# A change to a kernel

A Trainium2 kernel in raw Bass. Each change is traced through the code before it is run; then its result is given, and at the end why.

## The inputs

From the reference program:

~~~python
D_MODEL = 2048
BATCH = 1
SEQ = 256
DEPTH = 1
DEC_BATCH = 8
DEC_SEQ = 8
PAST_LEN = 2048
PAGE_SIZE = 128
D_MIX = 2 * D_MODEL
D_SSM = D_MIX // 2
D_CONV = D_MIX - D_SSM
SSD_HEAD_DIM = 64
SSD_HEADS = D_SSM // SSD_HEAD_DIM
SSD_GROUPS = 4
SSD_REP = SSD_HEADS // SSD_GROUPS
SSD_STATE = 128
SSD_CONV_W = 4
SSD_CHUNK = 128
D_XBC = D_SSM + 2 * SSD_GROUPS * SSD_STATE
CONF_CONV_W = 31
D_FF = 4 * D_MODEL
Z_END = D_SSM
XBC_END = Z_END + D_XBC
DT_END = XBC_END + SSD_HEADS
N_IN = DT_END + 2 * D_CONV
EPS = 1e-6
kernel_name = "hymba_ssd_conformer_sandwich_decoder_step"
_drawn_inputs = setup_inputs
def setup_inputs(seed: int = 0) -> dict:
    key = jax.random.key(seed)
    ks = jax.random.split(key, 24)
    nrm = lambda k, s, sc: jax.random.normal(k, s, jnp.float32) * sc
    dt0 = jnp.exp(jax.random.uniform(ks[8], (DEPTH, SSD_HEADS), jnp.float32) * (math.log(0.1) - math.log(0.001)) + math.log(0.001))
    dt_bias = dt0 + jnp.log(-jnp.expm1(-dt0))
    a_log = jnp.log(jax.random.uniform(ks[9], (DEPTH, SSD_HEADS), jnp.float32, 1.0, 16.0))
    return {
        "x_prompt": nrm(ks[0], (BATCH, SEQ, D_MODEL), 1.0),
        "x_sample": nrm(ks[1], (DEC_BATCH, DEC_SEQ, D_MODEL), 1.0),
        "state_ssm": nrm(ks[2], (DEPTH, DEC_BATCH, SSD_HEADS, SSD_HEAD_DIM, SSD_STATE), 0.3),
        "state_ssd_conv": nrm(ks[3], (DEPTH, DEC_BATCH, SSD_CONV_W - 1, D_XBC), 1.0),
        "state_conformer_conv": nrm(ks[4], (DEPTH, DEC_BATCH, CONF_CONV_W - 1, D_CONV), 0.5),
        "w_in": nrm(ks[5], (DEPTH, D_MODEL, N_IN), D_MODEL ** -0.5),
        "ssd_conv_w": nrm(ks[6], (DEPTH, SSD_CONV_W, D_XBC), SSD_CONV_W ** -0.5),
        "ssd_conv_b": nrm(ks[7], (DEPTH, D_XBC), 0.02),
        "dt_bias": dt_bias,
        "a_log": a_log,
        "d_skip": 1.0 + nrm(ks[10], (DEPTH, SSD_HEADS), 0.1),
        "ssd_norm_w": 1.0 + nrm(ks[11], (DEPTH, D_SSM), 0.05),
        "conf_conv_w": nrm(ks[12], (DEPTH, CONF_CONV_W, D_CONV), CONF_CONV_W ** -0.5),
        "conf_conv_b": nrm(ks[13], (DEPTH, D_CONV), 0.02),
        "conf_norm_w": 1.0 + nrm(ks[14], (DEPTH, D_CONV), 0.05),
        "conf_norm_b": nrm(ks[15], (DEPTH, D_CONV), 0.02),
        "w_out": nrm(ks[16], (DEPTH, D_MIX, D_MODEL), D_MIX ** -0.5),
        "norm_pre_mix": 1.0 + nrm(ks[17], (DEPTH, D_MODEL), 0.05),
        "norm_post_mix": 1.0 + nrm(ks[18], (DEPTH, D_MODEL), 0.05),
        "norm_pre_mlp": 1.0 + nrm(ks[19], (DEPTH, D_MODEL), 0.05),
        "norm_post_mlp": 1.0 + nrm(ks[20], (DEPTH, D_MODEL), 0.05),
        "w_up": nrm(ks[21], (DEPTH, D_MODEL, D_FF), D_MODEL ** -0.5),
        "w_down": nrm(ks[22], (DEPTH, D_FF, D_MODEL), D_FF ** -0.5),
    }
def setup_inputs(seed=0):
    import zlib
    import numpy as np
    out = dict(_drawn_inputs(seed))
    spreads = {}
    factors = {'conf_conv_b': 3.335, 'conf_norm_b': 6.93}
    for name, (base, spread) in spreads.items():
        noise = np.random.default_rng([zlib.crc32(name.encode()), seed]).standard_normal(out[name].shape)
        drawn = base * np.exp(spread * noise) if base else spread * noise
        out[name] = __import__('jax').numpy.asarray(drawn.astype(out[name].dtype))
    for name, factor in factors.items():
        out[name] = (out[name] * factor).astype(out[name].dtype)
    return out
~~~

## The kernel

This version passes the check below. Parts that the changes do not touch are left out, as marked.

~~~python
from contextlib import ExitStack
import numpy as np
import concourse.bass as bass
from concourse import mybir
F32 = mybir.dt.float32
F32R = mybir.dt.float32r
BF16 = mybir.dt.bfloat16
ALU = mybir.AluOpType
ACT = mybir.ActivationFunctionType
ds = bass.ds
P = 128
D = 2048
NT = D // P
SEQ = 256
NB, DS = 8, 8
TOK = SEQ + NB * DS
HEADS, HD, GROUPS, STATE = 32, 64, 4, 128
D_XBC = D + 2 * GROUPS * STATE
NX = D_XBC // P
# ... lines 20 to 24 left out
PEXT = HALO + SEQ
SEXT = HALO + DS
VLEN = PEXT + NB * SEXT
XPEXT = XHALO + SEQ
XSEXT = XHALO + DS
XLEN = XPEXT + NB * XSEXT
VNEW = HALO + NB * DS
XNEW = XHALO + NB * XHALO
# ... lines 33 to 44 left out
class Steps:
    def __init__(self, sem):
        self.sem, self.at, self.made = sem, 0, 0
    def inc(self, ins):
        ins.then_inc(self.sem, 1)
        self.at = self.at + 1
        self.made += 1
        return self.at
# ... lines 53 to 59 left out
def build(nc, x_prompt, x_sample, state_ssm, state_ssd_conv, state_conf, w_in, ssd_conv_w, ssd_conv_b,
# ... lines 61 to 63 left out
    with ExitStack() as ctx:
# ... lines 65 to 87 left out
        xb = place("xb", [P, NX, TOK], at=ar + NT * VLEN)
# ... lines 89 to 92 left out
        sst = place("sst", [NB * XHALO, D_XBC], at=ar + 15360)
# ... lines 94 to 101 left out
        bm = place("bm", [P, NB, P], at=sc + 1024)
        xd = place("xd", [P, 3, P], at=sc + 2048)
        xdd = place("xdd", [P, 3, P], at=sc + 2432)
        h0t = place("h0t", [P, NB, P], at=sc + 2816)
        pst = place("pst", [P, P], at=sc + 3840)
        s0s = place("s0s", [P, P], at=sc + 3968)
# ... lines 108 to 127 left out
        blk = place("blk", [P, NB])
# ... lines 129 to 135 left out
        xs = place("xs", [P, NX, NB * XHALO])
# ... lines 137 to 155 left out
        h0 = place("h0", [P, 2, NB, P], at=sm + 640)
        hout = place("hout", [P, NB, P], at=sm + 2688)
        ecb = place("ecb", [P, 192], at=sm + 3712)
        hts = place("hts", [P, P], at=sm + 3904)
        ysum = place("ysum", [P, TOK], at=sm + 4032)
        gss = place("gss", [P, GROUPS, TOK], at=sm + 4352)
# ... lines 162 to 175 left out
        ps = ctx.enter_context(nc.psum_tensor("ps", [P, 8, 512], F32))
# ... lines 177 to 183 left out
        dve_step, pool_step = sem("dve_step"), sem("pool_step")
# ... lines 185 to 211 left out
        xtile_trans, xd_ready, seg_done, exp_done, mixw_done = (
            sem("xtile_trans"), sem("xd_ready"), sem("seg_done"), sem("exp_done"),
            sem("mixw_done"))
        h0_in = [sem("h0_in0"), sem("h0_in1")]
        h0_trans, h0t_ready, pstart_done, hts_ready = (
            sem("h0_trans"), sem("h0t_ready"), sem("pstart_done"), sem("hts_ready"))
        selt_ready, cb_masked, span_done = sem("selt_ready"), sem("cb_masked"), sem("span_done")
        ecb_mm, ecb_ready, st_done, hnew_done, pst_done, y_done, y_read, g_done = (
            sem("ecb_mm"), sem("ecb_ready"), sem("st_done"), sem("hnew_done"), sem("pst_done"),
# ... lines 221 to 243 left out
        def v_sample(t, n, lo, hi):
            return vx[:, ds(t, n), PEXT:VLEN].rearrange("p n (b j) -> p n b j", b=NB)[:, :, :, lo:hi]
        def v_sample1(t, lo, hi):
            return vx[:, t, PEXT:VLEN].rearrange("p (b j) -> p b j", b=NB)[:, :, lo:hi]
        def seqs(ap):
            return ap.rearrange("p (b j) -> p b j", b=NB)
# ... lines 250 to 257 left out
        def _(sp):
            sp.dma_start(xn[0:NB * DS, 2, :], x_sample.rearrange("b s d -> (b s) d")).then_inc(x_in[2], 16)
# ... lines 260 to 337 left out
        def _(pool):
# ... lines 339 to 349 left out
            v = st.inc(pool.memset(blk[:], 1.0))
# ... lines 351 to 358 left out
            third = seqs(mtri[:, SEQ:TOK])
            v = st.inc(pool.affine_select(out=third, in_=third, compare_op=ALU.is_ge, fill=0.0, base=64,
                                          pattern=[[DS, NB], [1, DS]], channel_multiplier=-1))
            pool.wait_ge(pool_step, v)
            pool.affine_select(out=third, in_=third, compare_op=ALU.is_ge, fill=0.0, base=-64,
                               pattern=[[-DS, NB], [0, DS]], channel_multiplier=1)
            for part in range(3):
                v = st.inc(pool.affine_select(out=sel[:], in_=sel[:], compare_op=ALU.not_equal, fill=1.0,
# ... lines 367 to 369 left out
            v = st.inc(pool.affine_select(out=blk[:], in_=blk[:], compare_op=ALU.is_ge, fill=0.0, base=-64,
                                          pattern=[[-DS, NB]], channel_multiplier=1))
            pool.wait_ge(pool_step, v)
            pool.affine_select(out=blk[:], in_=blk[:], compare_op=ALU.is_ge, fill=0.0, base=64 + DS - 1,
                               pattern=[[DS, NB]], channel_multiplier=-1).then_inc(consts, 1)
# ... lines 375 to 387 left out
            def gather_v(i):
# ... lines 389 to 392 left out
                pool.tensor_copy(vst[:, :, 0:HALO], v_prompt(2 * i, 2, SEQ, PEXT))
# ... lines 394 to 396 left out
            def store_v(i):
                pool.wait_ge(vtok_ready, i + 1)
                pool.dma_start(p_cc[0, 0, :, ds(256 * i, 256)], vtok[0:HALO, :]).then_inc(vout, 16)
                pool.dma_start(s_cc[0, :, HALO - DS:HALO, ds(256 * i, 256)], vtok[HALO:VNEW, :]
                               ).then_inc(vout, 16)
            def sum_tile(j):
# ... lines 403 to 405 left out
                pool.tensor_tensor(msum[:, 0:SEQ], msum[:, 0:SEQ], vx[:, j, 0:SEQ], ALU.add)
                st.inc(pool.tensor_tensor(seqs(msum[:, SEQ:TOK]), seqs(msum[:, SEQ:TOK]),
                                          v_sample1(j, 0, DS), ALU.add))
# ... lines 409 to 434 left out
            pool.dma_start(s_cc[0, :, 0:HALO - DS, :], state_conf[0, :, DS:HALO, :]).then_inc(old_rows, 16)
# ... lines 436 to 490 left out
            def square_tile(i, j):
# ... lines 492 to 494 left out
                if j == 0:
                    st.inc(pool.tensor_tensor(gss[:, i, :], g, g, ALU.mult))
                    return
                v = st.inc(pool.tensor_tensor(sqp[:], g, g, ALU.mult))
                pool.wait_ge(pool_step, v)
                plain()
                st.inc(pool.tensor_tensor(gss[:, i, :], gss[:, i, :], sqp[:], ALU.add))
# ... lines 502 to 515 left out
            v = st.inc(pool.memset(acc2[:], 0.0))
            pool.wait_ge(pool_step, v)
            def square_pair(t0):
                plain()
                v = st.inc(pool.tensor_tensor(sq2[:], mix[:, ds(t0, 2), :], mix[:, ds(t0, 2), :], ALU.mult))
                pool.wait_ge(pool_step, v)
                plain()
                v = st.inc(pool.tensor_tensor(acc2[:], acc2[:], sq2[:], ALU.add))
# ... lines 524 to 529 left out
            pool.tensor_tensor(acc2[:, 0, :], acc2[:, 0, :], acc2[:, 1, :], ALU.add).then_inc(acc_done, 1)
            pool.wait_ge(rms_mm, 2)
            v = st.inc(pool.memset(acc2[:], 0.0))
            pool.wait_ge(pool_step, v)
            for r in range(7):
                pool.wait_ge(read_dve, 32 + r + 1)
                v = st.inc(pool.tensor_tensor(sq2[:], ya[:, 2 * r:2 * r + 2, :], ya[:, 2 * r:2 * r + 2, :],
                                              ALU.mult))
                pool.wait_ge(pool_step, v)
                v = st.inc(pool.tensor_tensor(acc2[:], acc2[:], sq2[:], ALU.add))
                pool.wait_ge(pool_step, v)
            pool.tensor_tensor(acc2[:, 0, :], acc2[:, 0, :], acc2[:, 1, :], ALU.add).then_inc(acc_done, 1)
# ... lines 542 to 545 left out
        def _(act):
# ... lines 547 to 550 left out
            def split(pair, kq, width=256):
# ... lines 552 to 554 left out
                act.activation(whi[:, kq, :, 0:width], raw[:, kq, :, 0:width], ACT.Copy).then_inc(hi_done, 1)
# ... lines 556 to 560 left out
            for r, c in enumerate((2, 0, 1)):
                n = P if c < 2 else NB * DS
# ... lines 563 to 570 left out
                if r == 0:
                    act.wait_ge(pmx_trans, 1)
                    act.activation(pmx[:], ps[:, 4, 480:480 + NT], ACT.Copy).then_inc(pmx_done, 1)
# ... lines 574 to 578 left out
            def first_halves(h):
                if h == 0:
                    act.wait_ge(raw_ready[0], 16)
                act.activation(whi[:, 0, 2 * h:2 * h + 2, :], raw[:, 0, 2 * h:2 * h + 2, :], ACT.Copy
                               ).then_inc(first_hi if h == 0 else hi_done, 1)
            def x_hi(t):
                act.activation(ahi[:, t, :], ps[:, 4 + t % 4, 0:TOK], ACT.Copy, scale=pmx[:, t:t + 1]
                               ).then_inc(ahi_done, 1)
            def x_keep(t):
                act.activation(xt0[:, t, :], ps[:, 4 + t % 4, 0:TOK], ACT.Copy).then_inc(x_copied, 1)
# ... lines 589 to 608 left out
            def conv_states(batch):
                act.wait_ge(xt_stored, 16)
                act.wait_ge(dt_mm, 1)
                for t in range(2 * batch, 2 * batch + 2):
                    act.wait_ge(cst_trans, t + 1)
                    act.activation(v_sample1(t, 0, HALO), ps[:, 7 - 3 * (t % 2), 0:NB * HALO].rearrange(
                        "p (b j) -> p b j", b=NB), ACT.Copy).then_inc(cst_done, 1)
            def xconv_states(h):
                act.wait_ge(sst_trans, h + 1)
                act.activation(xs[:, 12 * h:12 * h + 12, :], ps[:, 5, 0:288].rearrange("p (t r) -> p t r", t=12),
                               ACT.Copy).then_inc(sst_done, 1)
            def dt_part(c):
# ... lines 621 to 633 left out
                if c == 7:
                    act.wait_ge(dt_trans, 1)
                    act.activation(tcol[:], ps[:, 4, 0:288].rearrange("p (c r) -> p c r", c=3), ACT.Copy
# ... lines 637 to 642 left out
            def v_rows(i):
# ... lines 644 to 646 left out
                act.activation(vtok[:], ps[0:VNEW, 5, 0:256], ACT.Copy).then_inc(vtok_ready, 1)
            def conv_begin(j):
# ... lines 649 to 651 left out
                act.activation(vacc()[:, 0:SEQ], vx[:, j, k:k + SEQ], ACT.Identity, scale=w, bias=b)
                act.activation(seqs(vacc()[:, SEQ:TOK]), v_sample1(j, k, k + DS), ACT.Identity, scale=w,
# ... lines 654 to 679 left out
            act.activation(par[:, :, R_CONV:R_CONV + TAPS].rearrange("p t r -> p r t"),
                           ps[:, 5, 0:TAPS * NT].rearrange("p (r t) -> p r t", t=NT), ACT.Copy)
            act.activation(par[:, :, R_VEC:NROW].rearrange("p t r -> p r t"),
                           ps[:, 6, 0:P].rearrange("p (r t) -> p r t", t=NT), ACT.Copy)
            act.activation(sw[:].rearrange("p t r -> p r t"),
                           ps[:, 6, P:P + (XTAPS + 1) * NX].rearrange("p (r t) -> p r t", t=NX), ACT.Copy
                           ).then_inc(par_done, 1)
            act.wait_ge(dt_mm, 1)
            act.activation(dsum[:], ps[:, 4, 0:TOK], ACT.Copy).then_inc(dt_copied, 1)
# ... lines 689 to 692 left out
            def xbc_evac(i, p):
# ... lines 694 to 698 left out
                buf = xe[:, p, :, XPEXT:XLEN].rearrange("p n (b j) -> p n b j", b=NB)
                act.activation(buf[:, :, :, 0:XHALO],
                               xs[:, ds(4 * i + 2 * p, 2), :].rearrange("p n (b j) -> p n b j", b=NB), ACT.Copy)
                act.activation(xe[:, p, :, XHALO:XPEXT], ps[:, 2 * p:2 * p + 2, 0:SEQ], ACT.Copy)
                act.activation(buf[:, :, :, XHALO:XSEXT],
                               ps[:, 2 * p:2 * p + 2, SEQ:TOK].rearrange("p n (b j) -> p n b j", b=NB),
                               ACT.Copy).then_inc(read_act, 1)
# ... lines 706 to 711 left out
            def xbc_silu(i, p):
                act.wait_ge(xconv_done, 2 * i + p + 1)
                for n in range(2):
                    t = 4 * i + 2 * p + n
                    act.activation(xb[:, t, 0:SEQ], xacc(n)[:, 0:SEQ], ACT.Silu)
                    last = act.activation(seqs(xb[:, t, SEQ:TOK]), seqs(xacc(n)[:, XPEXT:XLEN])[:, :, 0:DS],
                                          ACT.Silu)
                last.then_inc(xb_done, 1)
            def x_rows(i):
# ... lines 721 to 723 left out
                act.activation(xtok[:], ps[0:XNEW, 5, :], ACT.Copy).then_inc(xtok_ready, 1)
# ... lines 725 to 762 left out
            def square_group(gg):
                act.wait_ge(cent_done, gg + 1)
                if gg == 3:
                    act.wait_ge(sq_added, 1)
                buf = sqb[gg if gg < 3 else 1]
                act.activation(buf[:, :, 0:SEQ], v_prompt(4 * gg, 4, 0, SEQ), ACT.Square)
                for n in range(4):
                    last = act.activation(seqs(buf[:, n, SEQ:TOK]), v_sample1(4 * gg + n, 0, DS), ACT.Square)
                last.then_inc(sq_ready, 1)
            z(0)
            with act.Fori(1, 3) as i:
                z(i)
            def conf_silu(gg):
                act.wait_ge(cn_done, gg + 1)
                for t in range(4 * gg, 4 * gg + 4):
                    w, b = par[:, t, R_NW:R_NW + 1], par[:, t, R_NB:R_NB + 1]
                    tile = cf[:, t, :]
                    last = act.activation(tile, tile, ACT.Silu, bias=b, scale=w)
                last.then_inc(silu_done, 1)
            act.wait_ge(vout, 2 * 16 * 8)
            act.wait_ge(xout, 2 * 16 * 6)
            for c in range(8):
                ahead(Q_Z, 3, c)
                if c == 2:
                    square_group(0)
                    square_group(1)
                if c == 3:
                    square_group(2)
                    square_group(3)
                    expect_root()
                if c == 5:
                    act.wait_ge(sq_used, 1)
                    root(rb[:], ps[:, 5, 0:TOK])
                if c == 6:
                    z_silu(3, 0)
            conf_silu(0)
            conf_silu(1)
            z_silu(3, 1)
            conf_silu(2)
            def load_h0(T, slot):
                act.dma_start(h0[:, slot], state_ssm[0].rearrange("b (t e) p n -> (e p) t b n", e=2)[:, T]
                              ).then_inc(h0_in[slot], 16)
            def store_h(T):
                act.wait_ge(hnew_done, T + 1)
                act.dma_start(s_ssm[0].rearrange("b (t e) p n -> (e p) t b n", e=2)[:, T], hout[:]
                              ).then_inc(hout_out, 16)
# ... lines 809 to 821 stand in the diff
                act.wait_ge(gn_mm, g + 1)
                act.activation(gss[:, g, :], ps[:, 5, 0:TOK], ACT.Copy).then_inc(gn_kept, 1)
            def gate_root(g):
                act.wait_ge(gn_kept, g + 1)
                act.activation(gss[:, g, :], gss[:, g, :], ACT.Sqrt, bias=eps[:, 0:1], scale=float(GROUPS)
                               ).then_inc(rooted, 1)
            def gate_hi(g):
                act.wait_ge(gn_done, g + 1)
                for t in range(4 * g, 4 * g + 4):
                    act.activation(ghi[:, t, :], zg[:, t, :], ACT.Copy, scale=par[:, t, R_SSD:R_SSD + 1]
                                   ).then_inc(ghi_done, 1)
            def wc(i, final=False):
                for j in range(4):
                    T = 4 * i + j
                    first = isinstance(i, int) and i == 0 and j == 0
                    ahead(Q_WC, i, 2 * j)
                    if j == 0:
                        act.wait_ge(bt_trans, i + 1)
                        act.activation(btok[:], ps[:, 4, 0:384].rearrange("p (c n) -> p c n", c=3), ACT.Copy
                                       ).then_inc(btok_ready, 1)
                    if first:
# ... lines 843 to 849 stand in the diff
                                   ).then_inc(h0t_ready, 1)
                    if not first:
                        act.wait_ge(hnew_done, T)
                    if not (final and j == 3):
                        load_h0(T + 1, (j + 1) % 2)
                    if j == 0 and i >= 2:
                        gate_hi(i - 2)
# ... lines 857 to 869 stand in the diff
                        act.activation(mix[:, ds(4 * i + 2 * p, 2), :], gemm_bank(0), ACT.Copy
                                       ).then_inc(read_act, 1)
                    if j == 1 and i >= 1:
                        gate_root(i - 1)
                    store_h(T)
            act.wait_ge(dt_ready, 1)
            act.wait_ge(xb_done, 12)
            act.wait_ge(msum_done, 1)
            load_h0(0, 0)
            act.wait_ge(cn_done, 4)
            for i in range(3):
                wc(i)
            wc(3, final=True)
            ahead(Q_WS, 0, 0)
            gate_hi(2)
            for c in range(1, 4):
                ahead(Q_WS, 0, c)
            gate_keep(3)
            gate_root(3)
            ahead(Q_WS, 0, 4)
            gate_hi(3)
            for c in range(5, 8):
                ahead(Q_WS, 0, c)
            with act.Fori(1, 4) as i:
                for c in range(8):
                    ahead(Q_WS, i, c)
            expect_root()
            ahead(Q_MLP, 0, 0)
            for n in range(2):
                act.wait_ge(mix_last, n + 1)
                act.activation(sqm[:, n, :], mix[:, NT - 2 + n, :], ACT.Square).then_inc(sqm_done, 1)
            act.wait_ge(rms_mm, 1)
            root(q1[:], ps[:, 4, 0:TOK])
            ahead(Q_MLP, 0, 1)
            def square_x1(g):
                act.activation(sqx[:, 4 * g:4 * g + 4, :], mix[:, 4 * g:4 * g + 4, :], ACT.Square
                               ).then_inc(sqx_done, 1)
            for t in range(NT):
                act.wait_ge(xp_done, t + 1)
                act.activation(ahi[:, t, :], mix[:, t, :], ACT.Copy, scale=par[:, t, R_PREMLP:R_PREMLP + 1]
                               ).then_inc(ahi_done, 1)
                if t % 4 == 3:
                    square_x1(t // 4)
# ... lines 913 to 916 left out
            def hidden(q, i, p):
# ... lines 918 to 921 left out
                act.activation(hhi[:, ds(4 * i + 2 * p, 2), :], hs[:], ACT.Copy).then_inc(hhi_done, 1)
# ... lines 923 to 927 left out
            def scaled(t):
                act.activation(yw[t // 12][:, t % 12, :], ya[:, t, :], ACT.Copy,
                               scale=par[:, t, R_POSTMLP:R_POSTMLP + 1]).then_inc(yw_done, 1)
            def keep_rows(g):
                act.wait_ge(x1_trans, g + 1)
                act.activation(yo[:, 0:2, 512 * g:512 * g + 512], ps[:, 4:6, :], ACT.Copy)
                rows, col = slice(64 * (g % 2), 64 * (g % 2) + 64), 1024 * (g // 2)
                act.activation(yo[rows, 2, col:col + 512], ps[0:64, 6, :], ACT.Copy).then_inc(x1_rows, 1)
# ... lines 936 to 948 left out
            def down(q, i, last=False):
                for c in range(8):
                    if not (last and c >= 6):
                        ahead(q_down(q), i, c)
                    if c % 4 == 3 and isinstance(q, int) and q == 0:
                        p = c // 4
                        act.wait_ge(weights_used, 4 * (q_down(q) + 2 * i + p) + 4)
                        act.activation(ya[:, ds(4 * i + 2 * p, 2), :], gemm_bank(p), ACT.Copy
# ... lines 957 to 988 left out
            for k, (g, c) in enumerate(OUT_BLOCKS):
                if c == 1:
                    act.wait_ge(out_done, k + 1)
                    act.dma_start(y_prompt[0, P:SEQ, 512 * g:512 * g + 512], yo[:, 1, 512 * g:512 * g + 512]
# ... lines 993 to 1001 left out
        def _(dve):
            st = Steps(dve_step)
# ... lines 1004 to 1012 left out
            dve.memset(xn[NB * DS:P, 2, :], 0.0).then_inc(xs_done, 1)
# ... lines 1014 to 1017 left out
            for r, c in enumerate((2, 0, 1)):
                n = P if c < 2 else NB * DS
# ... lines 1020 to 1059 left out
            dve.tensor_tensor(dfold[:], ident[:, 0:2 * HEADS], ident[:, 2 * HEADS:P], ALU.add).then_inc(fold_step, 1)
            dve.wait_ge(fold_step, 1)
            dve.tensor_tensor(dfold[:, 0:HEADS], dfold[:, 0:HEADS], dfold[:, HEADS:2 * HEADS], ALU.add
                              ).then_inc(fold_done, 1)
            def chain(ins):
                dve.wait_ge(dve_step, st.inc(ins))
# ... lines 1066 to 1068 left out
            def dt_part(c):
                if c == 0:
# ... lines 1071 to 1078 left out
                    chain(dve.memset(seqs(hw[:, CUM, SEQ:TOK])[:, :, 0:1], 0.0))
                if c == 1:
                    dve.wait_ge(dt_act, 2)
                    chain(dve.tensor_scalar(row(A), row(E), 2.0, None, ALU.add))
# ... lines 1083 to 1086 left out
                if c == 2:
                    for n in (15, 13, 11, 9, 7, 5, 3):
                        chain(dve.scalar_tensor_tensor(out=row(A), in0=row(A), scalar=1.0 / n, in1=row(S2),
                                                       op0=ALU.add, op1=ALU.mult))
                if c == 3:
                    chain(dve.scalar_tensor_tensor(out=row(A), in0=row(A), scalar=1.0, in1=row(E),
                                                   op0=ALU.add, op1=ALU.mult))
                    chain(dve.scalar_tensor_tensor(out=row(X), in0=row(A), scalar=2.0, in1=row(DTE),
                                                   op0=ALU.mult, op1=ALU.add))
                    chain(dve.tensor_scalar(row(A), row(X), dcol[:, 1:2], -1.0, ALU.mult, ALU.mult))
                    chain(dve.tensor_tensor_scan(out=row(E), data0=row(CUM), data1=row(A), initial=0.0,
                                                 op0=ALU.mult, op1=ALU.add))
# ... lines 1099 to 1103 left out
                    dve.tensor_tensor(seqs(hw[:, DL, SEQ:TOK]),
                                      seqs(hw[:, E, SEQ:TOK])[:, :, DS - 1:DS].to_broadcast([HEADS, NB, DS]),
                                      seqs(hw[:, E, SEQ:TOK]), ALU.subtract).then_inc(dt_dve, 1)
# ... lines 1107 to 1125 left out
            def make_v(i):
                dve.wait_ge(weights_used, 8 if isinstance(i, int) and i == 0 else 4 * (Q_GLU + 2 * i + 1) + 4)
                dve.wait_ge(read_act, i + 1)
                dve.tensor_tensor(v_prompt(2 * i, 2, HALO, PEXT), ps[:, 2:4, 0:SEQ], sg[:, :, 0:SEQ], ALU.mult)
                for n in range(2):
                    last = dve.tensor_tensor(v_sample1(2 * i + n, HALO, SEXT), seqs(ps[:, 2 + n, SEQ:TOK]),
                                             seqs(sg[:, n, SEQ:TOK]), ALU.mult)
# ... lines 1133 to 1136 left out
            def conv(j, c):
# ... lines 1138 to 1141 left out
                acc = (vacc()[:, 0:SEQ], seqs(vacc()[:, SEQ:TOK]))
                for k in range(CUTS[c] - 1, CUTS[c + 1] - 1, -1):
                    src = (vx[:, j, k:k + SEQ], v_sample1(j, k, k + DS))
                    for s in range(2):
                        if k < TAPS - 2:
                            dve.wait_ge(dve_step, part_at[s])
                        ins = dve.scalar_tensor_tensor(
                            out=acc[s] if k else src[s], in0=src[s], scalar=par[:, j, R_CONV + k:R_CONV + k + 1],
                            in1=acc[s], op0=ALU.mult, op1=ALU.add)
                        if k == 0 and s == 1:
                            ins.then_inc(conv_turn, 1)
                        else:
                            part_at[s] = st.inc(ins)
# ... lines 1155 to 1175 left out
            def xconv(i, p):
                dve.wait_ge(xacc_begun, 2 * i + p + 1)
                last_at = [0] * 2
                for k in range(XTAPS - 2, -1, -1):
                    for n in range(2):
                        t = 4 * i + 2 * p + n
                        acc = xacc(n)[:, 0:XLEN - XHALO]
                        if k < XTAPS - 2:
                            dve.wait_ge(dve_step, last_at[n])
                        ins = dve.scalar_tensor_tensor(out=acc, in0=xe[:, p, n, k:k + XLEN - XHALO],
                                                       scalar=sw[:, t, k:k + 1], in1=acc, op0=ALU.mult,
                                                       op1=ALU.add)
                        if k == 0 and n == 1:
                            ins.then_inc(xconv_done, 1)
                        else:
                            last_at[n] = st.inc(ins)
# ... lines 1192 to 1217 left out
            row_p = row[:, 0:SEQ].unsqueeze(1).to_broadcast([P, 4, SEQ])
            row_s = seqs(row[:, SEQ:TOK]).unsqueeze(1).to_broadcast([P, 4, NB, DS])
            def center(gg):
                v = v_prompt(4 * gg, 4, 0, SEQ)
                dve.tensor_tensor(v, v, row_p, ALU.subtract)
                v = v_sample(4 * gg, 4, 0, DS)
                dve.tensor_tensor(v, v, row_s, ALU.subtract).then_inc(cent_done, 1)
            def normalize(gg):
                dve.wait_ge(weights_used, 4 * (Q_WC - 1) + gg + 1)
                out = cf[:, 4 * gg:4 * gg + 4, :]
                dve.tensor_tensor(out[:, :, 0:SEQ], v_prompt(4 * gg, 4, 0, SEQ), row_p, ALU.mult)
                dve.tensor_tensor(out[:, :, SEQ:TOK].rearrange("p n (b j) -> p n b j", b=NB),
                                  v_sample(4 * gg, 4, 0, DS), row_s, ALU.mult).then_inc(cn_done, 1)
# ... lines 1231 to 1243 left out
            for n in range(3):
# ... lines 1245 to 1247 left out
                dve.tensor_tensor(sqb[0][:], sqb[0][:], sqb[n + 1 if n < 2 else 1][:], ALU.add
                                  ).then_inc(sq_added, 1)
            dve.wait_ge(sq_added, 3)
            dve.tensor_tensor(sqb[0][:, 0:2, :], sqb[0][:, 0:2, :], sqb[0][:, 2:4, :], ALU.add).then_inc(sq_added, 1)
# ... lines 1252 to 1277 left out
            def wc(i):
                for j in range(4):
                    T = 4 * i + j
                    first = isinstance(i, int) and i == 0 and j == 0
                    if not first:
                        ahead(Q_WC, i, 2 * j)
                    dve.wait_ge(xtile_trans, T + 1)
                    if not first:
                        dve.wait_ge(y_done, T)
                    dve.tensor_tensor(xd[:].rearrange("p c (h d) -> p c h d", h=2), xt3,
                                      tcol[:, :, ds(HEADS + 2 * T, 2)].unsqueeze(3).to_broadcast([P, 3, 2, HD]),
                                      ALU.mult)
                    dve.tensor_tensor(xdd[:].rearrange("p c (h d) -> p c h d", h=2), xt3,
                                      tcol[:, :, ds(2 * HEADS + 2 * T, 2)].unsqueeze(3).to_broadcast([P, 3, 2, HD]),
                                      ALU.mult).then_inc(xd_ready, 1)
                    cb = ps[:, 2, 0:TOK]
                    if j == 0:
                        dve.wait_ge(cb_done, i + 1)
                        dve.tensor_tensor(cb, cb, mtri[:], ALU.mult).then_inc(cb_masked, 1)
                        dve.wait_ge(cb_masked, i + 1)
                    if first:
                        conf_act(2)
                    dve.wait_ge(exp_done, 2 * T + 1)
                    dve.tensor_tensor(wgt[:, 0, :], cb, wgt[:, 0, :], ALU.mult).then_inc(mixw_done, 1)
                    if j == 0:
                        dve.wait_ge(btok_ready, i + 1)
                        if not first:
                            dve.wait_ge(st_done, 4 * i)
                        dve.tensor_tensor(bm[:], btok[:, 2, :].unsqueeze(1).to_broadcast([P, NB, P]),
                                          blk[:].unsqueeze(2).to_broadcast([P, NB, P]), ALU.mult
                                          ).then_inc(bm_ready, 1)
                    if j == 1 and i >= 2:
                        gate_lo(i - 2)
                    if j == 2 and i >= 1:
                        gate_scale(i - 1)
                    if j == 3 and i >= 1:
                        gate_mult(i - 1)
                    ahead(Q_WC, i, 0 if first else 2 * j + 1)
                    dve.wait_ge(exp_done, 2 * T + 2)
                    dve.tensor_tensor(wgt[:, 1, :], cb, wgt[:, 1, :], ALU.mult).then_inc(mixw_done, 1)
                    if first:
                        conf_act(3)
                        ahead(Q_WC, i, 1)
                    dve.wait_ge(st_done, T + 1)
                    dve.wait_ge(ecb_ready, T + 1)
# ... lines 1323 to 1337 stand in the diff
                        out=ysum[:], in0=xb[:, T, :], scalar=par[:, T, R_DSKIP:R_DSKIP + 1],
                        in1=ps[:, 5, 0:TOK], op0=ALU.mult, op1=ALU.add))
                    dve.wait_ge(dve_step, v2)
                    dve.tensor_tensor(ysum[:, P:TOK], ysum[:, P:TOK], yoff[:], ALU.add).then_inc(y_read, 1)
                    dve.wait_ge(y_read, T + 1)
                    dve.tensor_tensor(zg[:, T, :], ysum[:], zg[:, T, :], ALU.mult).then_inc(g_done, 1)
                    dve.wait_ge(g_done, T + 1)
            dve.wait_ge(dt_ready, 1)
            dve.wait_ge(read_act, 28)
            for i in range(4):
                wc(i)
            def first_ws():
                ahead(Q_WS, 0, 0)
                gate_lo(2)
                for c in range(1, 4):
                    ahead(Q_WS, 0, c)
                gate_scale(3)
                gate_mult(3)
                ahead(Q_WS, 0, 4)
                gate_lo(3)
                for c in range(5, 8):
                    ahead(Q_WS, 0, c)
                dve.wait_ge(hout_out, 16 * NT)
                for c in range(3):
                    last = dve.tensor_scalar(diag[:, c, :], ident[:], sx[:, c:c + 1], None, ALU.mult)
                last.then_inc(sdiag_done, 1)
                for p in range(2):
                    dve.wait_ge(weights_used, 4 * Q_WS + 7 + p)
                    m = mix[:, 2 * p:2 * p + 2, :]
                    dve.tensor_tensor(m, gemm_bank(p), m, ALU.add).then_inc(read_dve, 1)
            def scale_x(g):
                x = xr[:, 4 * g:4 * g + 4, :]
                dve.tensor_tensor(x, x, ps[:, 5, 0:TOK].unsqueeze(1).to_broadcast([P, 4, TOK]), ALU.mult
                                  ).then_inc(q1s_done, 1)
            def ws(i, last=False, scale_from=None):
                for c in range(8):
                    ahead(Q_WS, i, c)
                    if scale_from is not None and c in (1, 5):
                        scale_x(scale_from + c // 4)
                    if c % 4 == 3:
                        p = c // 4
                        if not (last and p):
                            dve.wait_ge(weights_used, 4 * (Q_WS + 2 * i + p) + 4)
                        if last and p:
                            for n in range(2):
                                dve.wait_ge(*((mix_tile, 1) if n == 0 else (weights_used, 4 * (Q_WS + 7) + 4)))
                                m = mix[:, NT - 2 + n, :]
                                ins = dve.tensor_tensor(m, ps[:, 2 + n, 0:TOK], m, ALU.add)
                                ins.then_inc(mix_last, 1)
                            dve.sem_inc(read_dve, 1)
                        else:
                            m = mix[:, ds(4 * i + 2 * p, 2), :]
                            dve.tensor_tensor(m, gemm_bank(p), m, ALU.add).then_inc(read_dve, 1)
# ... lines 1391 to 1412 left out
            def x1_sum(t):
                dve.wait_ge(t4_done, t + 1)
                dve.scalar_tensor_tensor(out=mix[:, t, :], in0=mix[:, t, :],
                                         scalar=par[:, t, R_POSTMIX:R_POSTMIX + 1], in1=t4[:, t % 4, :],
                                         op0=ALU.mult, op1=ALU.add).then_inc(xp_done, 1)
# ... lines 1418 to 1430 left out
            for g in range(1, 4):
                dve.wait_ge(sqx_done, g + 1)
                if g > 1:
                    dve.wait_ge(dve_step, v)
                v = st.inc(dve.tensor_tensor(sqx[:, 0:4, :], sqx[:, 0:4, :], sqx[:, 4 * g:4 * g + 4, :], ALU.add))
                if g == 1:
                    ahead(Q_MLP, 0, 6)
            dve.wait_ge(dve_step, v)
# ... lines 1439 to 1441 left out
            v = st.inc(dve.tensor_tensor(qq[:], q1[:], q1[:], ALU.mult))
            dve.wait_ge(dve_step, v)
            dve.wait_ge(rms_mm, 2)
            dve.scalar_tensor_tensor(out=qq[:], in0=qq[:], scalar=EPS, in1=ps[:, 5, 0:TOK], op0=ALU.mult,
                                     op1=ALU.add).then_inc(var2_done, 1)
# ... lines 1447 to 1473 left out
            def down(q, i, last=False):
                for c in range(8):
                    if not (last and c >= 6):
                        ahead(q_down(q), i, c)
                    if c % 4 == 3 and not (isinstance(q, int) and q == 0):
                        p = c // 4
                        if last and p:
                            for n in range(2):
                                dve.wait_ge(tile_used, n + 1)
                                m = ya[:, NT - 2 + n, :]
                                dve.tensor_tensor(m, ps[:, 2 + n, 0:TOK], m, ALU.add).then_inc(last_added, 1)
                                if n == 0:
                                    dve.wait_ge(acc_done, 3)
                                    dve.wait_ge(sqm_done, 3)
                                    dve.tensor_tensor(acc2[:, 0, :], acc2[:, 0, :], sqm[:, 0, :], ALU.add
# ... lines 1489 to 1492 left out
                        dve.tensor_tensor(m, gemm_bank(p), m, ALU.add).then_inc(read_dve, 1)
# ... lines 1494 to 1497 left out
            v = st.inc(dve.reciprocal(q1[:], q1[:]))
            dve.wait_ge(dve_step, v)
# ... lines 1500 to 1516 left out
            for k, (g, c) in enumerate(OUT_BLOCKS):
# ... lines 1518 to 1523 left out
                dve.scalar_tensor_tensor(out=rows_out, in0=ps[:, OUT_BANKS[k % 7], :], scalar=rcol[:, c:c + 1],
                                         in1=rows_out, op0=ALU.mult, op1=ALU.add).then_inc(out_done, 1)
        @block.tensor
        def _(pe):
# ... lines 1528 to 1607 left out
            for k in range(NT):
                own = slice(HEADS * (k % 4), HEADS * (k % 4) + HEADS)
# ... lines 1610 to 1721 left out
            def scan_front(i, j):
                T = 4 * i + j
                first = isinstance(i, int) and i == 0 and j == 0
                if j == 0:
                    if not first:
                        pe.wait_ge(pst_done, T)
                        pe.wait_ge(hts_ready, T)
# ... lines 1729 to 1732 left out
                    for c, off in enumerate((0, P, TOK - P)):
                        last = pe.transpose(ps[:, 4, c * P:(c + 1) * P], xb[:, NT + i, off:off + P], ident[:])
                    last.then_inc(bt_trans, 1)
                    for c, off in enumerate((0, P, TOK - P)):
                        hi = min((c + 1) * P, TOK)
                        last = pe.matmul(ps[:, 2, c * P:hi], xb[:, NT + i, off:off + P], xb[:, NT + GROUPS + i, c * P:hi],
# ... lines 1739 to 1741 left out
                else:
                    pe.wait_ge(pst_done, T)
                for c, off in enumerate((0, P, TOK - P)):
                    last = pe.transpose(ps[:, 4, c * P:(c + 1) * P], xb[:, T, off:off + P], ident[:])
# ... lines 1746 to 1749 left out
                    pe.wait_ge(hnew_done, T)
                for b in range(NB):
                    last = pe.transpose(ps[:, 6 + b // 4, (b % 4) * P:(b % 4 + 1) * P], h0[:, j % 2, b, :],
                                        ident[:])
                last.then_inc(h0_trans, 1)
                if j == 1 and i:
                    gate_mean(i - 1)
            def gate_mean(g):
                pe.wait_ge(gss_done, g + 1)
                pe.wait_ge(y_read, 4 * g + 5 if g < 3 else NT)
                pe.matmul(ps[:, 5, 0:TOK], mean1[:], gss[:, g, :], start=True, stop=True).then_inc(gn_mm, 1)
            def segment(T, e, first):
                if not (first and e == 0):
                    pe.wait_ge(exp_done, 2 * T + e)
                pe.matmul(ps[:, 3, 0:TOK], sel[:, ds(2 * T + e, 1)].to_broadcast([P, P]), cum3[:],
                          start=True, stop=True).then_inc(seg_done, 1)
            def within():
                for c in range(3):
                    lo, hi = c * P, min((c + 1) * P, TOK)
                    for e in range(2):
                        last = pe.matmul(ps[e * HD:(e + 1) * HD, 5, lo:hi], xd[:, c, e * HD:(e + 1) * HD],
                                         wgt[:, e, lo:hi], start=True, stop=True)
                return last
            def scan_back(i, j):
                T = 4 * i + j
                first = isinstance(i, int) and i == 0 and j == 0
                segment(T, 1, first)
                if not first:
                    pe.wait_ge(ecb_ready, T)
                pe.wait_ge(selt_ready, T + 1)
                pe.wait_ge(mixw_done, 2 * T + 1)
                pe.matmul(ps[:, 2, TOK:512], selt[:].rearrange("p h d -> p (h d)"),
                          ecum3[:, P:TOK], start=True, stop=True).then_inc(ecb_mm, 1)
                pe.wait_ge(xd_ready, T + 1)
                pe.wait_ge(btok_ready, i + 1)
                pe.matmul(ps[:, 4, 384:512], btok[:, 0, :], xdd[:, 0, :], start=True, stop=True
                          ).then_inc(pstart_done, 1)
                if not first:
                    pe.wait_ge(y_read, T)
                if j == 1 and i:
                    pe.wait_ge(gn_kept, i)
                pe.wait_ge(h0t_ready, T + 1)
                pe.wait_ge(bm_ready, i + 1)
                for h in range(2):
# ... lines 1794 to 1809 stand in the diff
                first = isinstance(i, int) and i == 0
                for j in range(4):
                    p, kq = j // 2, 2 * (j % 2)
                    if first and j < 2:
                        pe.wait_ge(act_ready, NT + 4 * kq + 4)
                    if kq == 0:
                        pe.wait_ge(read_act, 28 + 2 * i + p if not first or p else 27)
                    granule(Q_WC + 2 * i + p, kq, 0, ahi, alo)
                    scan_front(i, j)
                    if first and j < 2:
                        pe.wait_ge(act_ready, NT + 4 * kq + 8)
                    granule(Q_WC + 2 * i + p, kq + 1, 0, ahi, alo)
                    scan_back(i, j)
            for i in range(4):
                wc(i)
            def piece(s, slot, kq, bank, hi, lo, first=False):
                pe.wait_ge(lo_done[slot], s // 4 + 1)
                for n in range(2):
                    out = ps[:, bank + n, 0:TOK]
                    for k in range(4):
                        kk = 4 * kq + k
                        if first and n == 0:
                            pe.wait_ge(act_ready, 2 * NT + kk + 1)
                        wh, wl = whi[:, slot, k, n * P:(n + 1) * P], wlo[:, slot, k, n * P:(n + 1) * P]
                        pe.matmul(out, wh, hi[:, kk, :], start=(kk == 0), stop=False)
                        pe.matmul(out, wh, lo[:, kk, :], start=False, stop=False)
                        last = pe.matmul(out, wl, hi[:, kk, :], start=False, stop=(kk == NT - 1))
                last.then_inc(weights_used, 1)
            def gemm(pair0, i, hi, lo, counts, operand=None):
                for p in range(2):
                    for s, v in counts(p):
                        pe.wait_ge(s, v)
                    for kq in range(4):
                        if operand and p == 0:
                            pe.wait_ge(operand[0], operand[1] + operand[2] * (kq + 1))
                        granule(pair0 + 2 * i + p, kq, 2 * p, hi, lo)
            for s in range(8):
                p, kq = WS_FIRST[s]
                if s == 0:
                    pe.wait_ge(read_act, 36)
                if s == 2:
                    pe.wait_ge(mixw_done, 2 * NT)
                    pe.wait_ge(ecb_ready, NT)
                if s == 3:
# ... lines 1854 to 1915 left out
            def quarter(q, last_read):
# ... lines 1917 to 1923 left out
            def turn_x1(g):
# ... lines 1925 to 1927 left out
                for n in range(4):
                    t, cols = 4 * g + n, slice(n * P, (n + 1) * P)
                    pe.transpose(ps[:, 4, cols], mix[:, t, 0:P], ident[:])
                    pe.transpose(ps[:, 5, cols], mix[:, t, P:SEQ], ident[:])
                    last = pe.transpose(ps[0:64, 6, cols], mix[:, t, SEQ:TOK], ident[:])
                last.then_inc(x1_trans, 1)
            quarter(1, lambda p: [(read_act, 43 + p)])
            quarter(2, lambda p: [(read_dve, 15 + p)])
            quarter(3, lambda p: [(read_dve, 23 + p)])
# ... lines 1937 to 1955 left out
            def mean_rows(squares, first, stop):
# ... lines 1957 to 1959 left out
                for h in range(2):
                    last = pe.matmul(ps[64 * h:64 * h + 64, COL_BANKS[2], 0:1], squares[:, SEQ:TOK], mean1[:, 0:1],
                                     start=first, stop=stop)
                return last
            def turn_out(k):
# ... lines 1965 to 1967 left out
                for h in range(2 if c == 2 else 1):
                    for n in range(4):
                        t = 4 * (g + h) + n
                        rows, lo = (slice(0, P), c * P) if c < 2 else (slice(64 * h, 64 * h + 64), SEQ)
# ... lines 1972 to 1997 left out
_OUTS = [(1, SEQ, D), (NB, DS, D), (1, 1, HEADS, HD, STATE), (1, 1, XHALO, D_XBC), (1, 1, HALO, D),
         (1, NB, HEADS, HD, STATE), (1, NB, XHALO, D_XBC), (1, NB, HALO, D)]
# ... lines 2000 to 2014 left out
~~~

## The check

Each version is built for the chip and then run in the instruction-level simulator with its race detector on. The run must end, and the outputs must be finite and agree with the reference within bounds. A version can fail by a data race, a semaphore race, a deadlock, NaN or inf, wrong values, a read of memory that it has not written, or a refusal by the build. The simulator fills memory that was never written with NaN and refuses most reads of bytes that still belong to an earlier tile. The race detector takes semaphore waits and drains, with what follows from them, as order. Queue order serves between TensorE's matmuls and transposes, except in the row-tile case below; on another engine it does not order a compute instruction's write after an earlier compute instruction's read, whatever the distance. It also counts as data races, when nothing orders them, two engines on one PSUM bank and 32-partition quadrant, reads included; two matmuls from different row tiles of one tiling mode into one bank and quadrant; and two Pool instructions in which different Q7 cores both read or both write the same 16 partitions, the cores being counted from each operand's start partition. A wait on an engine's compute instruction covers its earlier compute instructions. Most reads of SBUF or PSUM bytes last written under another tensor's name are refused, padding included.

## Change 1, to the kernel above

~~~diff
--- before.py
+++ after.py
@@ -809,13 +809,14 @@
                 act.wait_ge(pst_done, T + 1)
                 act.dma_start(p_ssm[0, 0].rearrange("(t e) p n -> (e p) t n", e=2)[:, T], pst[:]
                               ).then_inc(pst_out, 16)
-            def decay(T, e):
+            def distances(T, e):
                 act.wait_ge(seg_done, 2 * T + e + 1)
                 for c in range(3):
                     lo, hi = c * P, min((c + 1) * P, TOK)
                     last = act.activation(wgt[:, e, lo:hi], ps[:, 3, lo:hi], ACT.Relu, scale=-1.0,
                                           bias=tcol[:, c, ds(2 * T + e, 1)])
                 last.then_inc(span_done, 1)
+            def decays(T, e):
                 act.wait_ge(span_done, 2 * T + e + 1)
                 act.activation(wgt[:, e, :], wgt[:, e, :], ACT.Exp, scale=-1.0).then_inc(exp_done, 1)
             def gate_keep(g):
@@ -843,7 +844,8 @@
                         conf_silu(3)
                     else:
                         act.wait_ge(y_done, T)
-                    decay(T, 0)
+                    distances(T, 0)
+                    decays(T, 0)
                     act.wait_ge(h0_trans, T + 1)
                     act.activation(h0t[:, 0:4, :], ps[:, 6, :].rearrange("p (b n) -> p b n", b=4), ACT.Copy)
                     act.activation(h0t[:, 4:8, :], ps[:, 7, :].rearrange("p (b n) -> p b n", b=4), ACT.Copy
@@ -857,13 +859,14 @@
                     if j == 1 and i >= 1:
                         gate_keep(i - 1)
                     ahead(Q_WC, i, 2 * j + 1)
+                    distances(T, 1)
+                    act.wait_ge(pstart_done, T + 1)
+                    act.activation(hts[:], ps[:, 4, 384:512], ACT.Copy).then_inc(hts_ready, 1)
                     act.wait_ge(ecb_mm, T + 1)
                     if not first:
                         act.wait_ge(y_read, T)
                     act.activation(ecb[:], ps[:, 2, TOK:512], ACT.Copy).then_inc(ecb_ready, 1)
-                    act.wait_ge(pstart_done, T + 1)
-                    act.activation(hts[:], ps[:, 4, 384:512], ACT.Copy).then_inc(hts_ready, 1)
-                    decay(T, 1)
+                    decays(T, 1)
                     if j % 2:
                         p = j // 2
                         act.wait_ge(weights_used, 4 * (Q_WC + 2 * i + p) + 4)
@@ -1323,15 +1326,15 @@
                     if not first:
                         dve.wait_ge(hout_out, 16 * T)
                         dve.wait_ge(pst_out, 16 * T)
-                    v = st.inc(dve.tensor_scalar(s0s[:], ps[:, 4, 0:P], ecb[:, P - 1:P], None, ALU.mult))
-                    dve.wait_ge(dve_step, v)
-                    dve.tensor_tensor(pst[:], ps[:, 4, P:2 * P], s0s[:], ALU.add).then_inc(pst_done, 1)
                     for b in range(NB):
                         col = P + DS * b + DS - 1
                         last = dve.scalar_tensor_tensor(
                             out=hout[:, b, :], in0=h0[:, j % 2, b, :], scalar=ecb[:, col:col + 1],
                             in1=ps[:, 6 + b // 4, (b % 4) * P:(b % 4 + 1) * P], op0=ALU.mult, op1=ALU.add)
                     last.then_inc(hnew_done, 1)
+                    v = st.inc(dve.tensor_scalar(s0s[:], ps[:, 4, 0:P], ecb[:, P - 1:P], None, ALU.mult))
+                    dve.wait_ge(dve_step, v)
+                    dve.tensor_tensor(pst[:], ps[:, 4, P:2 * P], s0s[:], ALU.add).then_inc(pst_done, 1)
                     dve.wait_ge(y_done, T + 1)
                     v1 = st.inc(dve.tensor_tensor(yoff[:], ps[:, 5, TOK:512], ecb[:], ALU.mult))
                     v2 = st.inc(dve.scalar_tensor_tensor(
@@ -1794,16 +1797,16 @@
                     own_rows = slice(64 + 32 * h, 96 + 32 * h)
                     pe.matmul(ps[:, 6 + h, :], xdd[own_rows, 2, :], bm[own_rows, 4 * h:4 * h + 4, :],
                               start=True, stop=True)
+                for b in range(NB):
+                    for e in range(4):
+                        quarter = slice(e * P // 4, (e + 1) * P // 4)
+                        pe.matmul(ps[quarter, 5, 448 + DS * b:456 + DS * b], h0t[:, b, quarter],
+                                  xb[:, NT + GROUPS + i, SEQ + DS * b:SEQ + DS * (b + 1)], start=True, stop=True)
                 pe.wait_ge(hts_ready, T + 1)
                 pe.matmul(ps[:, 5, TOK:448], hts[:], xb[:, NT + GROUPS + i, P:SEQ], start=True, stop=True)
                 for c in range(2):
                     last = pe.matmul(ps[:, 4, c * P:(c + 1) * P], xdd[:, c, :], btok[:, c, :], start=True, stop=True)
                 last.then_inc(st_done, 1)
-                for b in range(NB):
-                    for e in range(4):
-                        quarter = slice(e * P // 4, (e + 1) * P // 4)
-                        pe.matmul(ps[quarter, 5, 448 + DS * b:456 + DS * b], h0t[:, b, quarter],
-                                  xb[:, NT + GROUPS + i, SEQ + DS * b:SEQ + DS * (b + 1)], start=True, stop=True)
                 pe.wait_ge(mixw_done, 2 * T + 2)
                 within().then_inc(y_done, 1)
             def wc(i):
~~~

### Trace

**1. Hunks.**
- H1 (ACT): `decay` is split into `distances` (waits `seg_done`, reads bank 3, writes `wgt[:, e]`, increments `span_done`) and `decays` (waits `span_done`, Exp in place, increments `exp_done`).
- H2 (ACT): `decay(T, 0)` becomes both calls, back to back.
- H3 (ACT): the order becomes `distances(T, 1)`, `hts` copy (bank 4, 384:512), `ecb` copy (bank 2, 320:512), `decays(T, 1)`.
- H4 (DVE): the `hout` loop (banks 6, 7, `hnew_done`) moves ahead of `s0s`/`pst` (bank 4, `pst_done`).
- H5 (PE): the 32 quarter matmuls into bank 5, 448:512, move ahead of the `hts_ready` wait and `st_done`.

**2. Counts.** H1 and H2 emit the same instructions. `seg_done`, `span_done` and `exp_done` still count 2T+e+1: 1, 2 at T=0; 15, 16 at T=7; 31, 32 at T=15. No operand is new.

**3. Deadlock?** PE's order in `scan_back`: `segment(T,1)` (needs `exp_done` 2T+1), then `mixw_done` 2T+1, `ecb_mm`, `pstart_done`. ACT now waits `seg_done` 2T+2, `pstart_done` T+1, `ecb_mm` T+1, `y_read` T. In `scan_back` the PE producers need `decays(T,0)`, the previous trip's `ecb_ready`, `selt_ready` T+1, `btok_ready` i+1, and DVE work placed before `exp_done` 2T+2. None depends on `hts_ready` or `ecb_ready` of trip T. PE's `hts_ready` wait is met before ACT reaches the `ecb` copy. No cycle shows.

**4. `distances(T,1)` overwrites `wgt[:,1]` earlier.** Is the previous reader finished? That reader is `within()` of T-1, and ACT passed `act.wait_ge(y_done, T)` at the top of the trip. PE waited `mixw_done` 2T before that `within()`, which covers DVE's write. Bank 3's next write is `segment(T+1,0)`, which waits `exp_done` 2T+2, still issued after these reads through `span_done`.

**5. Bank 2, ACT's `ecb` copy against DVE's `cb` reads.** The Trainium skill, PSUM — Partial Sum Buffer, states that two engines on one bank and quadrant collide, reads included.
- DVE's first read (`mixw_done` 2T+1): PE waits on it before `ecb_mm`, and ACT waits `ecb_mm`. Ordered.
- DVE's second read waits `exp_done` 2T+2. `decays(T,1)` still follows the `ecb` copy on ACT, and a wait on an engine's compute instruction covers its earlier compute instructions. At T=0, `exp_done` 2 comes after `ecb_ready` 1.
- `ecb` overwrite: `y_read` T covers DVE's earlier `hout`, `s0s` and `yoff` reads.

**6. Bank 4, the `hts` copy.** It waits `pstart_done` T+1. DVE's `xt3` reads precede it through PE's `xd_ready` wait. PE's later writes to 0:256 follow `hts_ready`, and DVE's `s0s` read follows `st_done`. The copy no longer stands behind `y_read` T: is `hts` still being read? Its reader is PE's matmul of T-1, which precedes `pstart_done` T+1 on PE. DVE's `pst` read of T-1 precedes this trip's `xd_ready`. Both are covered.

**7. H4, semaphore order swapped.** `hnew_done` T+1 no longer implies `pst_done` T+1.
- PE bank 4 transposes wait `pst_done` T directly, in both the `j == 0` branch and the `else` branch. The first trip needs none.
- PE bank 6/7 transposes wait `hnew_done` T, which is exactly the `hout` loop.
- ACT's `load_h0` waits `hnew_done` T; on DVE, `h0` is read only by that loop.
- The `pst` store waits `pst_done` itself. Its call site is not printed.
- `hout` overwrite keeps `hout_out` 16T, and `pst` keeps `pst_out` 16T, both above the block.
- `s0s` overwrite: the previous `pst` read precedes `g_done`, which DVE waited on.
- Banks 6/7 at T: `st_done` T+1 covers the `bm` matmuls.

**8. H5, bank 5 order.** The quarter matmuls still follow `y_read` T, `gn_kept` i (j=1) and `h0t_ready` T+1. Each `first_mm` clears bits only, and every write here has `start=True`, so columns 448:512, 320:448 and 0:320 keep their data. All bank 5 writers contract over 128 rows, so queue order serves.

**9. H5, row tiles.** The quarter matmuls now directly follow 32-row matmuls at rows 64:96 (bank 6) and 96:128 (bank 7). They target bank 5, a different bank, so there is no row-tile clash there. Before the change, the `hts_ready` wait separated the two groups, but its chain began at `pstart_done`, earlier than the `bm` matmuls, so it ordered nothing about them.

**10. Does `st_done` lose cover?** It now also covers the quarter matmuls. During those writes DVE reads only banks 2 and earlier-waited ones; its bank 5 reads wait `y_done` T+1. `h0t` is next overwritten after ACT's `y_done` T+1 wait. At T=15 the final `ecb_ready` 16 and `mixw_done` 32 are unchanged.

**11. Weighing.** No unordered pair or cycle follows from the printed lines. The riskiest new access is PE's bank 4 rewrite once `pst` trails `hnew_done`, closed by `pe.wait_ge(pst_done, T)`. Waits in the omitted lines after the last trip cannot be checked. The version should pass.

Verdict before the run: it passes the check (chance of passing: 88 in 100).

### Result

The version passed the check.

## Why change 1 passed

A near version failed with a data race:

~~~text
PsumBankConflict: PSUM bank conflict (core 0): DVE READ(ps) and the earlier Activation READ(ps) both use PSUM bank 2, partitions 0-31, and nothing orders them: the earlier instruction is Activation instruction #442 and engine DVE is only synchronized with Activation instructions through #441.
Prior Instruction I-2444 : ACT Activation wait:S[ecb_mm]>=1 out=[dt.float32@ecb_125_set:[[192, 128], [1, 192]]] in=[dt.float32@ps_set+1344:[[4096, 128], [1, 192]], 0, 1, 0] func=ActivationFunctionType.Copy  update:S[ecb_ready]++1
[cut]
~~~

From that version to this one:

~~~diff
--- before.py
+++ after.py
@@ -863,9 +863,9 @@
                     act.wait_ge(pstart_done, T + 1)
                     act.activation(hts[:], ps[:, 4, 384:512], ACT.Copy).then_inc(hts_ready, 1)
-                    decays(T, 1)
                     act.wait_ge(ecb_mm, T + 1)
                     if not first:
                         act.wait_ge(y_read, T)
                     act.activation(ecb[:], ps[:, 2, TOK:512], ACT.Copy).then_inc(ecb_ready, 1)
+                    decays(T, 1)
                     if j % 2:
                         p = j // 2
@@ -1327,7 +1327,4 @@
                         dve.wait_ge(hout_out, 16 * T)
                         dve.wait_ge(pst_out, 16 * T)
-                    v = st.inc(dve.tensor_scalar(s0s[:], ps[:, 4, 0:P], ecb[:, P - 1:P], None, ALU.mult))
-                    dve.wait_ge(dve_step, v)
-                    dve.tensor_tensor(pst[:], ps[:, 4, P:2 * P], s0s[:], ALU.add).then_inc(pst_done, 1)
                     for b in range(NB):
                         col = P + DS * b + DS - 1
@@ -1336,4 +1333,7 @@
                             in1=ps[:, 6 + b // 4, (b % 4) * P:(b % 4 + 1) * P], op0=ALU.mult, op1=ALU.add)
                     last.then_inc(hnew_done, 1)
+                    v = st.inc(dve.tensor_scalar(s0s[:], ps[:, 4, 0:P], ecb[:, P - 1:P], None, ALU.mult))
+                    dve.wait_ge(dve_step, v)
+                    dve.tensor_tensor(pst[:], ps[:, 4, P:2 * P], s0s[:], ALU.add).then_inc(pst_done, 1)
                     dve.wait_ge(y_done, T + 1)
                     v1 = st.inc(dve.tensor_tensor(yoff[:], ps[:, 5, TOK:512], ecb[:], ALU.mult))
~~~

The tightest place is PSUM bank 2. ACT reads `ps[:, 2, TOK:512]` in the `ecb` copy, and DVE reads `cb = ps[:, 2, 0:TOK]` for `wgt[:, 1, :]`. The columns are disjoint. The check still counts two engines on one bank and quadrant as a race, reads included. The Trainium skill, PSUM — Partial Sum Buffer, states the same for the chip.

No semaphore of the copy guards that DVE read, because `dve.wait_ge(ecb_ready, T + 1)` comes later. The only guard is `dve.wait_ge(exp_done, 2 * T + 2)`. It works because `decays(T, 1)` stands after the `ecb` copy on ACT, and by the check's rule a wait on an engine's compute instruction covers its earlier compute instructions. The kernel before the change had the same protection, with `decay(T, 1)` after the copy.

The near version issued `decays(T, 1)` directly before the copy. Its message names the copy, I-2444, waiting `ecb_mm>=1`, so T=0; offset 1344 is 2·512+320. DVE is synchronized through Activation #441 and the copy is #442, which fits the Exp sitting one instruction ahead. The DVE instruction is cut from the message and is likely the `wgt[:, 1, :]` multiply. The earlier `cb` read is ordered through `mixw_done` 2T+1 and `ecb_mm`. This version on a chip: not run.

The trace in hindsight. Step 5 decided it. It found that DVE's second `cb` read waits `exp_done` 2T+2 and that `decays(T,1)` still follows the `ecb` copy.

Step 7 is false in "Its call site is not printed": lines 809 to 811 in the diff are the end of `store_h`, and `store_h(T)` is printed at the end of ACT's `wc`. Step 10's "DVE reads only banks 2 and earlier-waited ones" is not shown by the printed lines: in the first trip `conf_act(3)` also runs there, and its body is left out. Step 11 ranked the bank 4 rewrite as riskiest; the near version's failure lies in bank 2.

Steps 6 and 10 rested partly on left-out lines: the `xt3` definition and the first-trip `conf_act(3)`. The pass settles those and the tail waits of step 11 for the simulator.

To carry over. When instructions are reordered on one engine, list each semaphore increment that moves ahead of a PSUM access, and check whether another engine's access to that bank relied on that increment as its only order. Disjoint columns and read-only access do not exempt the pair.
